# A change to a kernel

A Trainium2 kernel in raw Bass. Each change is traced through the code before it is run; then its result is given, and at the end why.

## The inputs

From the reference program:

~~~python
D_MODEL = 1024
BATCH = 1
SEQ = 512
DEPTH = 1
GRID_W = 64
CTX_LEN = 256
SSD_EXPAND = 2
D_INNER = SSD_EXPAND * D_MODEL
SSD_HEADDIM = 64
SSD_HEADS = D_INNER // SSD_HEADDIM
SSD_GROUPS = 4
SSD_STATE = 128
SSD_CONV = 5
SSD_CHUNK = 128
D_BC = SSD_GROUPS * SSD_STATE
D_XBC = D_INNER + 2 * D_BC
POOL_WINDOWS = (2, 4, 8, 16)
POOL_WIDTH = D_MODEL
POOL_GROUPS = len(POOL_WINDOWS)
POOL_GROUP_DIM = POOL_WIDTH // POOL_GROUPS
IN_SPLITS = (D_INNER, D_INNER + D_XBC, D_INNER + D_XBC + 2 * SSD_HEADS,
             D_INNER + D_XBC + 2 * SSD_HEADS + POOL_WIDTH)
IN_COLS = IN_SPLITS[-1] + 2 * D_MODEL
MOE_GROUPS = 4
MOE_EXPERTS_PER_GROUP = 8
MOE_EXPERTS = MOE_GROUPS * MOE_EXPERTS_PER_GROUP
MOE_TOP_K = 2
D_EXPERT = 512
MOE_BLOCK = 256
DEEPNORM_ALPHA = (2.0 * DEPTH) ** 0.25
DEEPNORM_BETA = (8.0 * DEPTH) ** -0.25
NORM_EPS = 1e-5
HEAD_DIM = 64
ATTN_HEADS = 8
ATTN_WIDTH = ATTN_HEADS * HEAD_DIM
ROPE_DIM = HEAD_DIM // 4
ROPE_THETA = 500000.0
HG_HEADS = 4
def setup_inputs(seed=0):
    out = dict(first_inputs(seed))
    for name, value in second_inputs(seed + 1).items():
        if name != "x":
            out[name + "_2"] = value
    return out
def setup_inputs(seed=0):
    import zlib
    import numpy as np
    out = dict(_drawn_inputs(seed))
    spreads = {}
    factors = {'ctx': 3.192,
     'conv_b': 4.468,
     'd_skip': 3.529,
     'b_router_group': 4.961,
     'b_router_expert': 6.749,
     'ffn1_norm_2': 5.463,
     'mix_norm_2': 3.493,
     'q_norm_2': 8.0,
     'k_norm_2': 8.0,
     'hg_out_norm_2': 7.486,
     'ffn2_norm_2': 7.761}
    for name, (base, spread) in spreads.items():
        noise = np.random.default_rng([zlib.crc32(name.encode()), seed]).standard_normal(out[name].shape)
        drawn = base * np.exp(spread * noise) if base else spread * noise
        out[name] = __import__('jax').numpy.asarray(drawn.astype(out[name].dtype))
    for name, factor in factors.items():
        out[name] = (out[name] * factor).astype(out[name].dtype)
    return out
~~~

## The kernel

This version passes the check below. Parts that the changes do not touch are left out, as marked.

~~~python
from contextlib import ExitStack
import numpy as np
import concourse.bass as bass
from concourse import mybir
F32 = mybir.dt.float32
FR = mybir.dt.float32r
I32 = mybir.dt.int32
U32 = mybir.dt.uint32
ALU = mybir.AluOpType
ACT = mybir.ActivationFunctionType
AX = mybir.AxisListType
ALPHA = 2.0 ** 0.25
# ... lines 13 to 16 left out
NPAIR = 4
NBLK = 32 + NOV
NRAW = 4
NMORE = 5
NHL = 5
# ... lines 22 to 61 left out
class Signal:
    def __init__(self, sem, counted, step=1):
        self.sem, self.counted, self.step = sem, counted, step
        self.n, self.at = 0, {}
    def next(self, key=None):
        self.n += self.step
        if key is not None:
            self.at[key] = self.n
        return self.sem, self.step
    def mark(self, key):
        self.at[key] = self.n
    def when(self, key):
        return self.sem, self.counted.get(key, 1)
    def now(self):
        return self.sem, self.n
class Engine:
    def __init__(self, e):
        self.e, self.passed = e, {}
    def wait_ge(self, sem, value):
        if value > self.passed.get(sem.name, 0):
            self.e.wait_ge(sem, value)
            self.passed[sem.name] = value
class Banks:
    def __init__(self, banks, counted):
        self.banks, self.counted = banks, counted
        self.free = [(i, None, None) for i in range(len(banks))]
        self.of = {}
    def take(self, pe, key):
        i, signal, done = self.free.pop(0)
        if signal is not None:
# ... lines 92 to 94 left out
    def give(self, key, signal, done):
        self.free.append((self.of[key], signal, done))
# ... lines 97 to 114 left out
class Plan:
    def __init__(self, events):
        self.keys = [(key, kind) for what, key, kind in events if what == "take"]
        self.slot, self.before, self.half, self.half_before = [], [], [], []
        self.taken, self.done, self.lends, self.backs = {}, {}, [], []
        self.index = {key: n for n, (key, _kind) in enumerate(self.keys)}
        self.raw_free, self.half_free = [(i, None) for i in range(NRAW)], [(i, None) for i in range(NHL)]
        self.split, self.at = 0, 0
        kinds = [what for what, _k, _r in events]
        held = kinds.index("hold") if "hold" in kinds else len(kinds)
        until_hold = kinds[:held].count("take")
        self.limit = until_hold
        self.slots_now = NRAW
        for e, (what, key, _kind) in enumerate(events):
            if what == "take":
                self.advance()
                self.at += 1
                self.advance()
                self.taken[key] = self.split
            elif what == "done":
                n = self.index[key]
                if self.keys[n][1] == "raw":
                    self.raw_free.append((self.slot[n], n))
                else:
                    self.half_free.append((self.half[n], n))
                self.advance()
                self.done[key] = self.split
            elif what == "hold":
                self.limit = len(self.keys)
                self.advance()
            elif what == "lend":
                self.lends.append(len(self.slot))
                self.slots_now = NRAW + NMORE * (len(self.backs) + 1)
                self.raw_free += [(NRAW + NMORE * len(self.backs) + i, None) for i in range(NMORE)]
                back = [w for w, _k, _r in events].index("back", e)
                self.limit = len([w for w, _k, _r in events[:back] if w == "take"])
            else:
                self.raw_free = [x for x in self.raw_free if x[0] < NRAW]
                self.slots_now = NRAW
                self.limit = until_hold
                self.advance()
                self.backs.append(self.split)
    def advance(self):
        while len(self.slot) < self.limit and self.raw_free:
            slot, before = self.raw_free.pop(0)
            self.slot.append(slot)
            self.before.append(before)
        while self.split < min(len(self.slot), self.at + AHEAD):
            n = self.split
            half, before = None, None
            if self.keys[n][1] != "raw":
                if not self.half_free:
                    break
                half, before = self.half_free.pop(0)
                if self.slot[n] < self.slots_now:
                    self.raw_free.append((self.slot[n], n))
            self.half.append(half)
# ... lines 172 to 178 stand in the diff
        for n in range(6 * len(small)):
# ... lines 180 to 192 stand in the diff
        for name, a in tiles:
            n = len(self.order)
            self.tile_of[(j, name, a)] = n
            if not self.small[j]:
                self.first[n] = len(self.part_of)
                self.part_of += [(n, 0), (n, 1)]
            self.order.append((j, name, a))
        self.group[(kind, j)] = len(self.ends)
        self.ends.append(len(self.part_of))
    def upto(self, kind, j):
        g = self.group[(kind, j)]
        return min(self.ends[g] + AHEAD, self.ends[min(g + 1, len(self.ends) - 1)])
    def raw(self, n):
        return self.slots[self.at[n]]
    def free(self, sp, n):
        if n in self.first:
            sp.wait_ge(*self.w_lo.when(self.first[n] + 1))
        elif n >= 0:
            sp.wait_ge(*self.pe_out.when(("tile", n)))
# ... lines 212 to 223 stand in the diff
        return self.halves[:, i, 0, :], self.halves[:, i, 1, :], self.raw(n)[:, 1024 * p:1024 * p + 1024], n
    def hi(self, act, end):
# ... lines 226 to 232 stand in the diff
            self.hi_made += 1
    def lo(self, dve, end):
        while self.lo_made < end:
            h = self.lo_made
            hi, lo, raw, _n = self.part(h)
            dve.wait_ge(*self.w_hi.when(h))
            self.nc.vector.tensor_tensor(lo, raw, hi.bitcast(F32), ALU.subtract).then_inc(*self.w_lo.next(h))
            self.lo_made += 1
    def split(self, pe, j, name, a, k):
        h = self.first[self.tile_of[(j, name, a // 2)]] + a % 2
        pe.wait_ge(*self.w_lo.when(h))
        hi, lo, _raw, _n = self.part(h)
# ... lines 245 to 251 stand in the diff
        self.kept = kept
        self.pe_out, self.dve_out, self.act_out = pe_out, dve_out, act_out
        self.gathered, self.scattered = gathered, scattered
class Tile:
    def __init__(self, n, key, hi, lo):
        self.n, self.key, self.hi, self.lo = n, key, hi, lo
class Weights:
    def __init__(self, nc, I, source, slots, halves, events, loads, w_hi, w_lo, pe_out):
        self.nc, self.I, self.source, self.slots, self.halves = nc, I, source, slots, halves
        self.loads, self.w_hi, self.w_lo, self.pe_out = loads, w_hi, w_lo, pe_out
        self.events, self.plan = [], Plan(events)
        self.n = self.loaded = self.hi_made = self.lo_made = 0
    def raw(self, slot, shape):
        w = shape[1] * shape[2]
        return self.slots[slot][:, 0:w].rearrange("p (a b) -> p a b", a=shape[1])
    def take(self, pe, *key, kind="split"):
        n = self.n
        self.n += 1
        self.events.append(("take", key, kind))
        slot, half = (self.plan.slot[n], self.plan.half[n]) if self.plan.keys else (0, 0)
        shape = resolve(self.I, key).shape
        w = shape[1] * shape[2]
        if kind == "raw":
            pe.wait_ge(*self.loads[slot].when(n))
            return Tile(n, key, self.raw(slot, shape), None)
        pe.wait_ge(*(self.w_hi if kind == "whole" else self.w_lo).when(n))
        return Tile(n, key, *(self.halves[:, half, j, 0:w].rearrange("p (a b) -> p a b", a=shape[1]) for j in range(2)))
    def done(self, tile):
        self.events.append(("done", tile.key, None))
        self.pe_out.mark(("used", tile.n))
    def lend(self):
        self.events.append(("lend", None, None))
    def take_back(self):
        self.events.append(("back", None, None))
    def hold(self):
        self.events.append(("hold", None, None))
    def number(self):
        plan = Plan(self.events)
        for n, (_key, kind) in enumerate(plan.keys):
            self.loads[plan.slot[n]].next(n)
            if kind != "raw":
                self.w_hi.next(n)
            if kind == "split":
                self.w_lo.next(n)
    def load(self, sp, end):
        plan = self.plan
        while self.loaded < min(end, len(plan.keys)):
            n = self.loaded
            key, slot, before = plan.keys[n][0], plan.slot[n], plan.before[n]
            if before is not None and plan.keys[before][1] == "raw":
                sp.wait_ge(*self.pe_out.when(("used", before)))
            elif before is not None:
                sp.wait_ge(*(self.w_hi if plan.keys[before][1] == "whole" else self.w_lo).when(before))
            source = self.source(key)
            self.nc.sync.dma_start(self.raw(slot, source.shape), source).then_inc(*self.loads[slot].next(n))
            self.loaded += 1
# ... lines 308 to 311 left out
    def views(self, n):
# ... lines 313 to 315 left out
        return self.halves[:, h, 0, 0:w], self.halves[:, h, 1, 0:w], self.slots[self.plan.slot[n]][:, 0:w]
# ... lines 317 to 324 left out
    def hi(self, act, *key, taken=False, itself=False):
        while self.hi_made < (self.upto(key) if itself else self.end(key, taken)):
            n = self.hi_made
            self.hi_made += 1
            if self.plan.keys[n][1] == "raw":
                continue
            hi, _lo, raw = self.views(n)
            act.wait_ge(*self.loads[self.plan.slot[n]].when(n))
            if self.plan.half_before[n] is not None:
                act.wait_ge(*self.pe_out.when(("used", self.plan.half_before[n])))
            self.nc.scalar.activation(hi, raw, ACT.Copy).then_inc(*self.w_hi.next(n))
    def lo(self, dve, *key, taken=False, itself=False):
        while self.lo_made < (self.upto(key) if itself else self.end(key, taken)):
            n = self.lo_made
            self.lo_made += 1
            if self.plan.keys[n][1] != "split":
                continue
            hi, lo, raw = self.views(n)
            dve.wait_ge(*self.w_hi.when(n))
            self.nc.vector.tensor_tensor(lo, raw, hi.bitcast(F32), ALU.subtract).then_inc(*self.w_lo.next(n))
def build(nc, I, outT, counted):
    first = counted is None
# ... lines 347 to 349 left out
    with ctx:
# ... lines 351 to 357 left out
        pe, dve, act, pool, sp = (Engine(e) for e in (nc.tensor, nc.vector, nc.scalar, nc.gpsimd, nc.sync))
        pe_out, dve_out, act_out, pool_out = (signal(n) for n in ("pe_out", "dve_out", "act_out", "pool_out"))
# ... lines 360 to 362 left out
        x_load = [signal(f"x_load{i}", 16) for i in range(8 + NPAIR)]
        x_hi, x_lo = signal("x_hi"), signal("x_lo")
# ... lines 365 to 378 left out
        at = [0]
        def place(name, shape, dt=F32, off=None):
            w = 1
            for x in shape[1:]:
                w *= x
            o_ = at[0] if off is None else off
            w = (w + 7) // 8 * 8
            if off is None:
                at[0] += w
            assert o_ + w <= WORDS, (name, o_ + w)
            return nc.alloc_sbuf_tensor_at(name, shape, dt, offset=base + 4 * o_)
        cur = [0]
        def here(name, shape, dt=F32):
            w = 1
            for x in shape[1:]:
                w *= x
            t_ = place(name, shape, dt, off=cur[0])
            cur[0] += (w + 7) // 8 * 8
            return t_
        def phase(start):
            cur[0] = start
# ... lines 400 to 407 left out
        raw = place("raw", [128, NRAW, 1024])
        HLB = place("HLB", [128, NHL, 2, 1024], FR)
        km = place("km", [128, NKM])
        pc = place("pc", [128, NPC])
        pr = place("pr", [128, NPR])
        HT_AT = at[0]
        HTh = place("HTh", [128, 8, 512], FR)
        HTl = place("HTl", [128, 8, 512], FR)
        mod = place("mod", [128, 48, 2])
        sm = place("sm", [128, 80])
        wk = place("wk", [128, 4, 2])
        gi = place("gi", [128, 4, 8], U32)
        vi = place("vi", [128, 4, 8], U32)
        eidi = place("eidi", [128, NOV + 1], I32)
        ix = place("ix", [128, 2, NBLK], U32)
        ixs = place("ixs", [128, 2, NBLK], U32)
        WROW, WROWS = (place("WROW" + p, [128, NBLK]) for p in ("", "S"))
        eids = place("eids", [128, 32], I32)
        SQ = place("SQ", [128, 512])
        RA = place("RA", [128, 512])
        TMP_AT = at[0]
        TMP = [place(f"tmp{i}", [128, 512]) for i in range(6)]
        DEC = at[0]
        dec = place("dec", [128, 6, 64])
        acs2 = place("acs2", [128, 4, 2, 64])
        acs = acs2[:, :, 0, :]
        src = place("src", [128, 4, 64])
        eacs = place("eacs", [128, 4, 64])
        tw = place("tw", [128, 4, 64])
        etot = place("etot", [128, 4, 64])
        cw = place("cw", [128, 2, 64])
        ats = place("ats", [128, 512], FR)
        oneh = place("oneh", [128, 64, 1], FR)
        DEC_END = at[0]
        W0 = at[0]
        XT = place("XT", [128, 8, 512])
        W1 = at[0]
# ... lines 445 to 459 left out
        CTt = here("CTt", [128, 512])
        Bt = here("Bt", [128, 4, 128])
        CBT = here("CBT", [128, 512])
        XC = here("XC", [128, 2, 512])
        Bc = here("Bc", [128, 2, 128])
        ST = [here(f"ST{d}", [128, 512]) for d in range(2)]
        XCW = here("XCW", [128, 2, 512])
        CA.append(here("CA2", [128, 776]))
        dg = here("dg", [128, 8])
        coef = here("coef", [128, 4, 8])
        FB = [here(f"FB{i}", [128, 512]) for i in range(2)]
        SC = here("SC", [128, 8, 32])
        assert cur[0] <= W0 + 4096 + 8192
        E4 = [[TMP[0], TMP[1]], [TMP[2], TMP[3]]]
        SE = [TMP[2], TMP[3]]
        DG = TMP[2]
        MROW = XCW[:, 0, :]
        TQ = [TMP[4], TMP[5]]
        ZB = [SQ2, RA]
        phase(W1)
        ACC = here("ACC", [128, 8, 512])
        AT = cur[0]
        YL_ = here("YL_", [128, 8, 512], FR)
        YH = here("YH", [128, 8, 512], FR)
        phase(W0)
        UU = [[here(f"U{i}{p}", [128, 4, 256], FR) for p in "hl"] for i in range(2)]
        phase(AT)
        YPh = here("YPh", [128, 8, 512], FR)
        YPl = here("YPl", [128, 8, 512], FR)
        DD = [[here(f"D{i}{p}", [128, 2, 512], FR) for p in "hl"] for i in range(2)]
        EARLY_YZ, SPARE = 6, 3
        phase(AT + 8192)
        YZB = [here(f"YZB{i}", [128, 512]) for i in range(EARLY_YZ)]
        phase(AT + 8192)
        YHs = here("YHs", [128, SPARE, 512], FR)
        YLs = here("YLs", [128, SPARE, 512], FR)
        phase(AT + 8192)
        MGs = here("MGs", [128, 4, 2, 512], FR)
        phase(AT)
        MGt = here("MGt", [128, 4, 2, 512], FR)
        MG = [(MGs if k < 4 else MGt)[:, k % 4, :, :] for k in range(8)]
        phase(W1 + 2048)
        HR = here("HR", [128, 4, 1024])
        rt = here("rt", [128, 5500])
        LGT = here("LGT", [36, 512])
        assert cur[0] <= AT + 8192
        phase(W1)
# ... lines 507 to 525 stand in the diff
        phase(W1)
        FAh = here("FAh", [128, 11, 512], FR)
        FAl = here("FAl", [128, 11, 512], FR)
        phase(W1)
        HV = here("HV", [128, 4, 512])
        MX = here("MX", [128, 8, 512])
        RST = here("RST", [128, 512])
        AT2 = cur[0]
        QT = here("QT", [128, 4, 512])
        KT = here("KT", [128, 4, 512])
        VV = here("VV", [128, 4, 512])
        AL = here("AL", [128, 1280])
        CS = here("CS", [128, 2, 512])
        PT = [here(f"PT{i}", [128, 4, 128]) for i in range(2)]
        MS = [here(f"ms{i}", [128, 8]) for i in range(3)]
        PB = [TMP[0], TMP[1], here("PB2", [128, 512])]
        AL_AT = [0, 128, 384, 768]
        phase(DEC)
        GG, EX, ATT, HGB = (here("hg" + n_, [128, 512])[:, :] for n_ in "abcd")
        RN = here("RN", [128, 512])
        assert cur[0] <= DEC_END
        phase(DEC)
        RC = here("RC", [128, 4, 512])
        assert cur[0] <= DEC_END
        phase(DEC)
        PICK = here("PICK", [128, 512], FR)
        YOh, YOl = (here("YO" + p, [128, 8, 128], FR) for p in "hl")
        assert cur[0] <= DEC_END
        phase(DEC)
        IDR = here("IDR", [128, 384], FR)
        SHIFT = [IDR[:, 128:384], IDR[:, 0:256]]
        ZZ = here("ZZ", [128, 8, 64])
        RR = here("RR", [128, 1024])
        MU_STD = here("MU_STD", [128, 512])
        assert cur[0] <= DEC_END
        QS = [EX, GG]
        QD, KD, KW, FF = TMP[2][:, :], TMP[3][:, :], TMP[4][:, :], TMP[5][:, :]
        KWT = RA[:, :].rearrange("p (t n) -> p t n", t=4)
        REC = SQ[:, :]
        SS = [CS[:, i // 4, (i % 4) * 128:(i % 4 + 1) * 128] for i in range(8)]
        phase(AT2)
        MXh = here("MXh", [128, 8, 512], FR)
        MXl = here("MXl", [128, 8, 512], FR)
        ro = [0]
        def rc(*shape):
            w = 1
            for x in shape:
                w *= x
            v = rt[:, ro[0]:ro[0] + w]
            ro[0] += w
            assert ro[0] <= 5500
# ... lines 577 to 626 left out
        ring = Weights(nc, I, lambda k: resolve(I, k),
                       [raw[:, i, :] for i in range(NRAW)] + [early[:, i, :] for i in range(NMORE)], HLB,
# ... lines 629 to 646 left out
        def pe_modulation(blocks):
# ... lines 648 to 657 left out
            for b in blocks:
                bank = psum.take(pe, ("mrow", b))
                pe.wait_ge(*act_out.when("silu"))
                for a in range(4):
                    w = ring.take(pe, "wada", b, a, kind="raw")
# ... lines 663 to 680 left out
        def pe_start():
# ... lines 682 to 684 left out
            for q in range(FIRST):
                first_tiles.append(ring.take(pe, "wz", q))
# ... lines 687 to 701 left out
        def pe_modulation_later():
            for b in range(4, 12):
                bank = psum.take(pe, ("mrow", b))
                for a in range(4):
                    w = ring.take(pe, "wada", b, a, kind="raw")
# ... lines 707 to 769 left out
        PLACE = {xc: n % 3 for n, xc in enumerate(xc for order in ORDER for _kind, xc in order)}
# ... lines 771 to 780 left out
        def pe_scan(gap):
# ... lines 782 to 828 left out
            for g in range(4):
                made = []
                for kind, xc in ORDER[g]:
# ... lines 832 to 843 left out
                    made.append((kind, xc))
# ... lines 845 to 869 left out
                for step in range(4):
                    cs_ = (step, 3 - step)
                    for d in range(2):
                        bank = psum.take(pe, ("off", g, step, d))
# ... lines 874 to 877 left out
                        mm(bank[:, :], CTt[:, cols(cs_[d])], ST[d][:, :], start=True, stop=True).then_inc(
                            *pe_out.next(("off", g, step, d)))
# ... lines 880 to 890 left out
                    for d in range(2):
                        psum.give(("off", g, step, d), dve_out, ("tq", g, step, d))
# ... lines 893 to 907 left out
                pe_out.mark(("scanned", g))
# ... lines 909 to 917 left out
        def pe_branches(gating):
            pe_out.mark("scan")
# ... lines 920 to 939 left out
            for s_ in range(5):
                if s_ < 4:
                    g = s_
                    U = UU[g % 2]
                    ws = [ring.take(pe, "pm", g, a, kind="whole") for a in range(2)]
# ... lines 945 to 989 left out
            for c in range(8):
# ... lines 991 to 996 left out
                if c == 2:
                    raw_wr = ring.take(pe, "wr", 1, kind="raw")
# ... lines 999 to 1035 left out
        def pe_router():
            def rows(i, q):
                bank = psum.take(pe, ("hr", i, q))
                pe.wait_ge(*dve_out.when("shifts"))
                for k in range(4):
                    for part in (HTh, HTl):
                        pair = bank[:, 256 * (k // 2):256 * (k // 2) + 256]
                        ins = mm(pair, part[:, 4 * q + k, cols(i)], SHIFT[k % 2], start=(k == 0 and part is HTh), stop=False)
# ... lines 1044 to 1089 left out
            pe_out.mark("offset")
# ... lines 1091 to 1114 left out
        def pe_weight_row():
# ... lines 1116 to 1121 left out
            pe_out.mark("routed")
        def first_ranks(p):
            return km[:, KM["ident"] + 64 * (p % 2):KM["ident"] + 64 * (p % 2) + 32]
        def pe_slots():
            bank = psum.take(pe, "slots")
# ... lines 1127 to 1130 left out
            ins.then_inc(*pe_out.next("slots"))
            psum.give("slots", dve_out, "ixs")
# ... lines 1133 to 1139 left out
        def pe_experts(tiles, psum, S, blocks):
            def turn_in(j):
                i = j % 2
                for q in range(1 if tiles.small[j] else 2):
# ... lines 1144 to 1148 left out
                    psum.give(("xg", j, q), S.act_out if tiles.small[j] else S.dve_out, ("xg", j, q))
            def gate_up(j):
                for name in ("eg", "eu"):
                    bank = psum.take(pe, (name, j))
                    for a in range(4):
# ... lines 1154 to 1161 left out
                        S.pe_out.mark(("part", h))
                        if S.kept and j == 0 and name == "eg" and a == 1:
                            pe_weight_row()
                            pe_slots()
                psum.give(("eg", j), S.act_out, ("silu", j))
                psum.give(("eu", j), S.dve_out, ("g", j))
            def small_gate_up(j):
                pe.wait_ge(*S.act_out.when(("xg", j, 0)))
                bank = psum.take(pe, ("gu", j))
                for a in range(2):
                    n0, gate = tiles.whole(pe, j, "eg", a, 4)
                    n1, up = tiles.whole(pe, j, "eu", a, 4)
# ... lines 1174 to 1180 left out
                    ins.then_inc(*S.pe_out.next(("eg" if a == 0 else "eu", j, 3)))
                    S.pe_out.mark(("tile", n0))
                    S.pe_out.mark(("tile", n1))
                psum.give(("gu", j), S.dve_out, ("g", j))
            def turn_mid(j):
                bank = psum.take(pe, ("gt", j))
                pe.wait_ge(*S.dve_out.when(("g", j)))
                for k in range(2 if tiles.small[j] else 4):
                    ins = transpose(bank[:, cols(k)], GT[:, cols(k)], K("ident"))
                ins.then_inc(*S.pe_out.next(("gt", j)))
                psum.give(("gt", j), S.act_out if tiles.small[j] else S.dve_out, ("gt", j))
            def down(j):
                pe.wait_ge(*S.dve_out.when(("gt", j)))
                bs = [psum.take(pe, ("yo", j, n)) for n in range(2)]
                for k in range(4):
# ... lines 1196 to 1201 left out
                    S.pe_out.mark(("part", h))
                for n in range(2):
                    psum.give(("yo", j, n), S.dve_out if S.kept == j else S.act_out, ("yo", j, n))
            def small_down(j):
                pe.wait_ge(*S.act_out.when(("gt", j)))
                bank = psum.take(pe, ("yo", j, 1))
                for a in range(2):
                    n_, w = tiles.whole(pe, j, "ed", a, 2)
                    for kk in range(2):
                        k = 2 * a + kk
                        g = GTs[:, k % 2, 64 * (k // 2):64 * (k // 2) + 64]
# ... lines 1213 to 1215 left out
                    S.pe_out.mark(("tile", n_))
# ... lines 1217 to 1219 left out
            for j in range(len(blocks)):
                (small_gate_up if tiles.small[j] else gate_up)(j)
# ... lines 1222 to 1225 left out
                if j:
                    (small_down if tiles.small[j - 1] else down)(j - 1)
# ... lines 1228 to 1284 left out
        def pe_ffn_first(name, w1, w3, between):
            tiles = [(w_, f) for f in range(2) for w_ in (w1, w3)]
            ws = []
            for n, (w_, f) in enumerate(tiles):
                w = ring.take(pe, w_, f)
                ws.append(w)
# ... lines 1291 to 1303 left out
        def pe_ffn(name, w1, w3, w2, between=None):
# ... lines 1305 to 1307 left out
            for half in range(2):
# ... lines 1309 to 1333 left out
                if half == 0:
                    pe_out.mark(("down", name))
# ... lines 1336 to 1398 left out
        def pe_out_early():
            ws = []
            for c in range(EARLY_OUT):
                w = ring.take(pe, "wo2", c)
                ws.append(w)
# ... lines 1404 to 1471 left out
        def pe_mix():
            pe_out.mark("mix")
# ... lines 1474 to 1517 left out
            pe_out.mark("mixed")
# ... lines 1519 to 1548 left out
        def act_fill():
# ... lines 1550 to 1563 left out
            for s in spilled:
                s.mark("all")
# ... lines 1566 to 1640 left out
        def act_scan(gap):
# ... lines 1642 to 1686 left out
            chunks = [xc for order in ORDER for _kind, xc in order]
            for g in range(4):
                made = []
                for kind, xc in ORDER[g]:
# ... lines 1691 to 1708 left out
                    made.append((kind, xc))
# ... lines 1710 to 1856 left out
        def act_router():
# ... lines 1858 to 1864 left out
            for q in range(2):
# ... lines 1866 to 1871 left out
                if q == 0:
                    act.wait_ge(*dve_out.when("wt"))
                    activation(wt[:, :, 0:5], wt[:, :, 0:5], ACT.Exp).then_inc(*act_out.next("w"))
                    act_out.mark("routed")
# ... lines 1876 to 1880 left out
        def act_experts(tiles, psum, S, blocks):
            def turn_in(j):
                if j:
                    act.wait_ge(*S.pe_out.when(("eu", j - 1, 3)))
                if tiles.small[j]:
# ... lines 1886 to 1895 left out
            def last(j):
# ... lines 1897 to 1899 left out
                if tiles.small[j]:
# ... lines 1901 to 1920 left out
            for j in range(len(blocks)):
                tiles.hi(act, tiles.upto("gu", j))
# ... lines 1923 to 1927 left out
                if tiles.small[j]:
                    act.wait_ge(*S.pe_out.when(("eu", j, 3)))
                    activation(GT[:, 0:256], psum[("gu", j)][:, 0:256], ACT.Silu).then_inc(*S.act_out.next(("silu", j)))
                else:
                    act.wait_ge(*S.pe_out.when(("eg", j, 3)))
                    activation(GT[:, :], psum[("eg", j)][:, :], ACT.Silu).then_inc(*S.act_out.next(("silu", j)))
# ... lines 1934 to 1944 left out
                if tiles.small[j]:
                    activation(GTs, psum[("gt", j)][:, 0:256].rearrange("p (k n) -> p k n", k=2), ACT.Copy).then_inc(
# ... lines 1947 to 2145 left out
        def rest(out, whole, hi, key):
            tensor_tensor(out, whole, hi.bitcast(F32), ALU.subtract).then_inc(*dve_out.next(key))
# ... lines 2148 to 2195 left out
        def dve_start():
            nc.vector.memset(SC[:, :, :], 0.0).then_inc(*dve_out.next("sc0"))
            dve.wait_ge(*params_in.when("pc"))
            def rows(x, j, h, l, moved, key, ks):
                for k in list(ks) + [None]:
                    if k is not None:
                        tensor_scalar(x[:, k, :], x[:, k, :], mod[:, 8 + k, j:j + 1], mod[:, k, j:j + 1], ALU.mult,
                                      ALU.add).then_inc(*dve_out.next((moved, k)))
                    if k != ks[0]:
                        b = ks[-1] if k is None else k - 1
# ... lines 2206 to 2244 left out
        def dve_scan(gap):
# ... lines 2246 to 2314 left out
            chunks = [(kind, xc) for order in ORDER for kind, xc in order]
            for g in range(4):
                made = []
                for kind, xc in ORDER[g]:
# ... lines 2319 to 2324 left out
                    elif m > 2:
                        had, before = chunks[m - 3]
                        if had != "c":
                            dve.wait_ge(*pe_out.when(("turnc", before)))
                        if had != "x":
                            dve.wait_ge(*pool_out.when((had + "t", before % 4)))
# ... lines 2331 to 2342 left out
                    made.append((kind, xc))
# ... lines 2344 to 2378 left out
                for step in range(4):
                    cs_ = (step, 3 - step)
                    if step < 3:
# ... lines 2382 to 2386 left out
                        for d in range(2):
                            dve.wait_ge(*pe_out.when(("off", g, step, d)))
# ... lines 2389 to 2398 left out
                    for d in range(2):
                        dve.wait_ge(*pe_out.when(("off", g, step, d)))
                        if step:
                            dve.wait_ge(*pool_out.when(("y", g, step - 1, d)))
                        tensor_tensor(r8(TQ[d][:, :]), r8(psum[("off", g, step, d)][:, :]),
# ... lines 2404 to 2407 left out
                for h in range(8):
# ... lines 2409 to 2415 left out
                    if g == 3 and h in (3, 5, 7):
                        dve.wait_ge(*pe_out.when(("off", 3, 3, 1)))
# ... lines 2418 to 2420 left out
                dve_out.mark(("y", g))
                dve_out.mark(("scanned", g))
# ... lines 2423 to 2568 left out
        def dve_router():
# ... lines 2570 to 2746 left out
            dve_out.mark("routed")
# ... lines 2748 to 2750 left out
        def dve_slots():
            dve.wait_ge(*pe_out.when("slots"))
            tensor_scalar(ixf, psum["slots"][:, 64:64 + 2 * NBLK].rearrange("p (a n) -> p a n", a=2), 2.0, K("half", 1),
# ... lines 2754 to 2759 left out
        def dve_experts(tiles, psum, S, blocks):
            def turn_in(j):
                if tiles.small[j]:
# ... lines 2763 to 2768 left out
            def last(j):
# ... lines 2770 to 2773 left out
                tiles.free(dve, tiles.last_in[11])
# ... lines 2775 to 2791 left out
            for j in range(len(blocks)):
                tiles.lo(dve, tiles.upto("gu", j))
# ... lines 2794 to 2796 left out
                dve.wait_ge(*S.pe_out.when(("eu", j, 3)))
                if tiles.small[j]:
                    tensor_tensor(GT[:, 0:256], GT[:, 0:256], psum[("gu", j)][:, 256:512], ALU.mult).then_inc(
                        *S.dve_out.next(("g", j)))
                else:
                    tensor_tensor(GT[:, :], GT[:, :], psum[("eu", j)][:, :], ALU.mult).then_inc(*S.dve_out.next(("g", j)))
# ... lines 2803 to 2813 left out
                if not tiles.small[j]:
# ... lines 2815 to 2818 left out
        def dve_combine():
# ... lines 2820 to 2822 left out
            def both(i):
# ... lines 2824 to 2847 left out
            def remainder(t, *ks):
                for k in ks:
# ... lines 2850 to 2853 left out
                    dve_out.mark(("n1", k))
            ring.lo(dve, "f11", 0, itself=True)
            both(0)
            ring.lo(dve, "f13", 0, itself=True)
            both(1)
# ... lines 2859 to 2862 left out
            both(2)
            moe(0, 3)
            both(3)
# ... lines 2866 to 3029 left out
        def dve_mix():
# ... lines 3031 to 3060 left out
            for n in range(34):
# ... lines 3062 to 3075 left out
                if 0 <= n - 1 < 32:
# ... lines 3077 to 3084 left out
                    if m == 0:
                        ring.lo(dve, "w2i", 1, 1)
                        nc.vector.memset(SS[0], 0.0).then_inc(*dve_out.next())
                        for h in range(4):
                            dve_out.mark(("carried", h, 0))
# ... lines 3090 to 3126 left out
        def pool_scan():
            pool.wait_ge(*dve_out.when("sq0"))
            gating = iter(())
            for g in range(4):
# ... lines 3131 to 3155 left out
                pool_out.mark(("scanned", g))
# ... lines 3157 to 3163 left out
        def pool_branches(gating):
# ... lines 3165 to 3228 left out
            pool_out.mark("routed")
        def pool_experts(tiles, S, blocks):
            def gather(j):
                i, b = j % 2, blocks[j][0]
                if j > 1:
                    pool.wait_ge(*S.pe_out.when(("xg", j - 2, 0 if tiles.small[j - 2] else 1)))
                if tiles.small[j]:
# ... lines 3236 to 3243 left out
            def scatter(j):
# ... lines 3245 to 3248 left out
                if tiles.small[j]:
# ... lines 3250 to 3269 left out
            for j in range(len(blocks)):
                if j + 2 < len(blocks):
                    if j + 2 == S.kept:
                        pool.wait_ge(*S.pe_out.when(("xg", j, 0 if tiles.small[j] else 1)))
# ... lines 3274 to 3296 left out
        def pool_mix():
            pool.wait_ge(*pe_out.when("mix"))
            pool.wait_ge(*dve_out.when(("nm", 7)))
            pool.wait_ge(*act_out.when(("nm", 7)))
            nc.gpsimd.dma_start(CS[:, :, :], I["cs"]).then_inc(*tables_in.next("cs"))
            nc.gpsimd.dma_start(AL[:, :], I["al"]).then_inc(*tables_in.next("al"))
            nc.gpsimd.dma_start(RST[:, :], I["rst"]).then_inc(*tables_in.next("rst"))
            for m in range(8):
                n = TMP[2 + m % 2][:, :]
                pool.wait_ge(*dve_out.when(("qkn", m)))
                pool.wait_ge(*tables_in.when("rst"))
                pool.wait_ge(*pool_out.now())
                nc.gpsimd.tensor_tensor(TMP[4][:, :], n, CS[:, 0, :], ALU.mult).then_inc(*pool_out.next(("rot", m)))
                pool.wait_ge(*pool_out.now())
                pool.wait_ge(*dve_out.when(("swap", m)))
                nc.gpsimd.tensor_tensor((QT if m < 4 else KT)[:, m % 4, :], TMP[4][:, :], n, ALU.add).then_inc(
                    *pool_out.next(("qk", m)))
        def gaps(filler, later):
            def gap(n, more=False, between=None):
                if more:
                    next(later, None)
                if between:
                    between()
                for _i in range(n):
                    next(filler, None)
                if more:
                    next(later, None)
            return gap
        nc.sync.dma_start(pc[:, :], I["pc"]).then_inc(*params_in.next("pc"))
        act_start()
        ring.lend()
        pe_start()
        dve_start()
        fillers = pe_fill(), act_fill(), dve_fill()
        laters = pe_modulation_later(), act_modulation_later(), dve_modulation_later()
        gatings = [scan(gaps(filler, later)) for scan, filler, later in
                   zip((pe_scan, act_scan, dve_scan), fillers, laters)]
        gatings.append(pool_scan())
        for filler in fillers + laters:
            for _f in filler:
                pass
        found = {}
        def weights(j, name, a):
            if j < 2:
                w = I[name][j]
            else:
                if j not in found:
# ... lines 3344 to 3356 stand in the diff
        pool_branches(gatings[3])
        ring.load(sp, ring.start_of("f11", 0))
        sp.wait_ge(*w_lo.when(ring.start_of("wo", 7)))
        sp.wait_ge(*w_lo.when(ring.start_of("wr", 0)))
        sp.wait_ge(*pe_out.when(("used", ring.start_of("wr", 1))))
        tiles.load(sp, 2)
        sp.wait_ge(*pe_out.when(("used", ring.start_of("wo", 7))))
        tiles.load(sp, 4)
        sp.wait_ge(*pe_out.when(("square", 1)))
        sp.wait_ge(*act_out.when("std"))
        tiles.load(sp, 5)
        sp.wait_ge(*pe_out.when(("rows", 0)))
        tiles.load(sp, 7)
        sp.wait_ge(*pe_out.when(("rows", 1)))
        tiles.load(sp, 9)
        sp.wait_ge(*pe_out.when("offset"))
        tiles.load(sp, 10)
        pe_router()
        act_router()
        dve_router()
        pool.wait_ge(*dve_out.when("ix"))
        pool.wait_ge(*pe_out.when(("xg", 0, 1)))
        pool.wait_ge(*h2_out.when(("rows", 1)))
        tiles.load(sp, 12)
        sp.wait_ge(*pe_out.when("routed"))
        sp.wait_ge(*act_out.when("routed"))
        S = Signals(pe_out, dve_out, act_out, gathered, scattered, kept=31)
        blocks = [(e, e) for e in range(32)]
        sp.wait_ge(*dve_out.when("ixs"))
        tiles.load(sp)
        pe_experts(tiles, psum, S, blocks)
        act_experts(tiles, psum, S, blocks)
        dve_experts(tiles, psum, S, blocks)
        pool_experts(tiles, S, blocks)
        for s in (pe_out, dve_out, act_out):
            s.mark("experts")
        engines = (pe, dve, act, pool, sp)
        for e in engines:
            e.wait_ge(*dve_out.when("eid"))
        nov = nc.values_load(eidi[0:1, NOV:NOV + 1], min_val=0, max_val=NOV)
        passed = [dict(e.passed) for e in engines]
        with nc.If(nov > 0):
            o_pe, o_dve, o_act, o_hi, o_lo = (signal("o_" + n) for n in ("pe", "dve", "act", "hi", "lo"))
            o_load = [signal(f"o_load{i}", 16) for i in range(2)]
            S = Signals(o_pe, o_dve, o_act, [signal(f"o_gathered{i}", 16) for i in range(2)], signal("o_scattered", 16))
            for e in engines:
                for s in (pe_out, dve_out, act_out):
# ... lines 3404 to 3411 left out
            tiles2 = ExpertTiles(nc, [False] * NOV, theirs, raw_pairs, 3 * NOV * [0, 1], HLB, o_load, o_hi, o_lo, o_pe)
            psum2 = Banks([psum.banks[i] for i, _s, _d in psum.free], counted.get("o_banks", {}))
# ... lines 3414 to 3425 left out
        for i in (0, 1, 4):
            tiles.free(sp, tiles.last_in[i])
        ring.hold()
        ring.load(sp, ring.start_of("f11", 0) + NRAW)
        sp.wait_ge(*pe_out.when(("eu", 31, 3)))
# ... lines 3431 to 3456 left out
        if first:
            ring.number()
        table = {name: s.at for name, s in made.items()}
        table.update(tiles=ring.events, banks=psum.of, o_banks=psum2.of)
        assert first or table == counted, [n for n in table if table[n] != counted[n]]
        return table
def program(nc, arrays, counted):
    aps = {n: nc.dram_tensor("in_" + n, a.shape, F32, kind="ExternalInput").ap() for n, a in arrays.items()}
# ... lines 3465 to 3541 left out
def _lay_out(x):
    a = {k: np.asarray(v) for k, v in x.items()}
# ... lines 3544 to 3557 left out
    r = {
# ... lines 3559 to 3567 left out
        "eg": _parts(a["w_expert_gate"][0]), "eu": _parts(a["w_expert_up"][0]), "ed": _parts(a["w_expert_down"][0]),
# ... lines 3569 to 3573 left out
    r.update(_constants())
    return r
def kernel(**inputs):
# ... lines 3577 to 3582 left out
    r = _run(nc, [{"in_" + k: v for k, v in arrays.items()}], core_ids=[0])
    y = r.results[0]["out_x"]
    return np.ascontiguousarray(y.transpose(2, 1, 0).reshape(1, 512, 1024))
~~~

## The check

Each version is built for the chip and then run in the instruction-level simulator with its race detector on. The run must end, and the outputs must be finite and agree with the reference within bounds. A version can fail by a data race, a semaphore race, a deadlock, NaN or inf, wrong values, a read of memory that it has not written, or a refusal by the build. The simulator fills memory that was never written with NaN and refuses most reads of bytes that still belong to an earlier tile. The race detector takes semaphore waits and drains, with what follows from them, as order. Queue order serves between TensorE's matmuls and transposes, except in the row-tile case below; on another engine it does not order a compute instruction's write after an earlier compute instruction's read, whatever the distance. It also counts as data races, when nothing orders them, two engines on one PSUM bank and 32-partition quadrant, reads included; two matmuls from different row tiles of one tiling mode into one bank and quadrant; and two Pool instructions in which different Q7 cores both read or both write the same 16 partitions, the cores being counted from each operand's start partition. A wait on an engine's compute instruction covers its earlier compute instructions. Most reads of SBUF or PSUM bytes last written under another tensor's name are refused, padding included.

## Change 1, to the kernel above

~~~diff
--- before.py
+++ after.py
@@ -172,7 +172,7 @@
             self.half_before.append(before)
             self.split += 1
 class ExpertTiles:
-    def __init__(self, nc, small, source, slots, at, halves, loads, hi_made, lo_made, pe_out):
+    def __init__(self, nc, small, source, slots, at, halves, loads, hi_made, lo_made, pe_out, whole=None):
         self.nc, self.small, self.source, self.slots, self.halves = nc, small, source, slots, halves
         self.loads, self.w_hi, self.w_lo, self.pe_out = loads, hi_made, lo_made, pe_out
         self.at, self.before, had = at, [], {}
@@ -180,13 +180,13 @@
             self.before.append(had.get(self.at[n], -1))
             had[self.at[n]] = n
         self.last_in = had
+        self.matrices, self.load_of = whole or (lambda n: None), {}
         self.order, self.tile_of, self.first, self.part_of, self.ends, self.group = [], {}, {}, [], [], {}
         self.loaded = self.hi_made = self.lo_made = 0
         n = len(small)
         for j in range(n + 1):
             if j < n:
-                self.add(j, "gu", [("eg", 0), ("eu", 0), ("eg", 1), ("eu", 1)] if small[j]
-                         else [("eg", 0), ("eg", 1), ("eu", 0), ("eu", 1)])
+                self.add(j, "gu", [("eg", 0), ("eg", 1), ("eu", 0), ("eu", 1)])
             if j:
                 self.add(j - 1, "down", [("ed", 0), ("ed", 1)])
     def add(self, j, kind, tiles):
@@ -212,12 +212,22 @@
     def load(self, sp, end=None):
         while self.loaded < (len(self.order) if end is None else end):
             n = self.loaded
+            both = self.matrices(n)
             self.free(sp, self.before[n])
-            source = self.source(*self.order[n])
+            if both is not None:
+                self.free(sp, self.before[n + 1])
+            j, name, a = self.order[n]
+            source = self.source(j, name, a if both is None else None)
             k = source.shape[1]
-            self.nc.sync.dma_start(self.raw(n).rearrange("p (k n) -> p k n", k=k), source).then_inc(
-                *self.loads[self.at[n]].next(n))
-            self.loaded += 1
+            out = self.raw(n) if both is None else both
+            landed = self.loads[self.at[n]]
+            self.nc.sync.dma_start(out.rearrange("p (k n) -> p k n", k=k), source).then_inc(*landed.next(n))
+            if both is not None:
+                landed.mark(n + 1)
+            self.loaded += 1 if both is None else 2
+    def landed(self, n):
+        first = n - 1 if n and self.matrices(n - 1) is not None else n
+        return self.loads[self.at[first]].when(n)
     def part(self, h):
         n, p = self.part_of[h]
         i = h % NHL
@@ -226,7 +236,7 @@
         while self.hi_made < end:
             h = self.hi_made
             hi, _lo, raw, n = self.part(h)
-            act.wait_ge(*self.loads[self.at[n]].when(n))
+            act.wait_ge(*self.landed(n))
             if h >= NHL:
                 act.wait_ge(*self.pe_out.when(("part", h - NHL)))
             self.nc.scalar.activation(hi, raw, ACT.Copy).then_inc(*self.w_hi.next(h))
@@ -245,7 +255,7 @@
         return h, hi.rearrange("p (k n) -> p k n", k=k), lo.rearrange("p (k n) -> p k n", k=k)
     def whole(self, pe, j, name, a, k):
         n = self.tile_of[(j, name, a)]
-        pe.wait_ge(*self.loads[self.at[n]].when(n))
+        pe.wait_ge(*self.landed(n))
         return n, self.raw(n).rearrange("p (k n) -> p k n", k=k)
 class Signals:
     def __init__(self, pe_out, dve_out, act_out, gathered, scattered, kept=None):
@@ -507,19 +517,20 @@
         XGh, XGl = (here("XG" + p, [128, 8, 128], FR) for p in "hl")
         XG = [here(f"XG{i}", [128, 1024]) for i in range(2)]
         YO = [here(f"YO{i}", [128, 1024]) for i in range(2)]
-        pairs = [here("pair2", [128, 2048])]
-        EARLY_YI = cur[0]
+        EARLY_YI = cur[0] + 2048
+        matrix = {4: here("matrix4", [128, 4096])[:, :]}
+        GTS_AT = cur[0] + 512
         GT = here("GT", [128, 512])
         GTh, GTl = (here("GT" + p, [128, 4, 128], FR) for p in "hl")
-        pairs.append(here("pair3", [128, 2048]))
         assert cur[0] <= AT + 8192
         phase(AT + 8192)
-        pairs = [here(f"pair{i}", [128, 2048]) for i in range(2)] + pairs
+        matrix[0] = raw[:, 0:4, :].rearrange("p a b -> p (a b)")
+        matrix[2] = here("matrix2", [128, 4096])[:, :]
+        for i, off in ((6, HT_AT), (8, HT_AT + 4096), (10, TMP_AT + 1024)):
+            matrix[i] = place(f"matrix{i}", [128, 4096], off=off)[:, :]
+        assert DEC == TMP_AT + 3072
         XGs = place("XGs", [128, 4, 128], off=W1)[:, :, :]
-        GTs = place("GTs", [128, 2, 128], off=EARLY_YI + 512)[:, :, :]
-        ht_pairs = [place(f"ht_pair{i}", [128, 2048], off=HT_AT + 2048 * i) for i in range(4)]
-        tmp_pair = place("tmp_pair", [128, 2048], off=TMP_AT + 1024)
-        dec_pair = place("dec_pair", [128, 2048], off=DEC)
+        GTs = place("GTs", [128, 2, 128], off=GTS_AT)[:, :, :]
         phase(W1)
         YI = here("YI", [128, 4, 2, 1024])
         assert cur[0] == EARLY_YI
@@ -3344,13 +3355,17 @@
                     sp.wait_ge(*dve_out.when("eids"))
                     found[j] = nc.sync.value_load(eids[0:1, j:j + 1], min_val=0, max_val=31)
                 w = I[name][bass.ds(found[j], 1)].rearrange("e p k n -> p (e k) n")
+            if a is None:
+                return w
             return w[:, 2 * a:2 * a + 2, :] if name == "ed" else w[:, 4 * a:4 * a + 4, :]
-        others_at = [2, 3, 10, 6, 8, 7, 9, 11]
+        others_at = [2, 3, 6, 7, 8, 9, 10, 11]
+        def whole(n):
+            return matrix[at[n]] if 10 <= n < 186 and n % 2 == 0 else None
+        at = [0, 1, 2, 3, 10, 6, 8, 7, 9, 11, *12 * [0, 1, 4, 5, *others_at], *4 * [4, 5, 0, 1, *others_at]]
         raw_pairs = [raw[:, 2 * i:2 * i + 2, :].rearrange("p a b -> p (a b)") for i in range(2)]
         tiles = ExpertTiles(nc, [j > 1 and j % 2 == 0 for j in range(32)], weights,
-                            raw_pairs + [p[:, :] for p in pairs + ht_pairs + [tmp_pair, dec_pair]],
-                            [0, 1, *others_at, *12 * [0, 1, 4, 5, *others_at], *4 * [4, 5, 0, 1, *others_at]],
-                            HLB, x_load, x_hi, x_lo, pe_out)
+                            [matrix[i // 2 * 2][:, 2048 * (i % 2):2048 * (i % 2) + 2048] for i in range(12)],
+                            at, HLB, x_load, x_hi, x_lo, pe_out, whole)
         pe_branches(gatings[0])
         act_branches(gatings[1])
         dve_branches(gatings[2])
~~~

### Trace

1. Hunks, in the diff's order.
   - `ExpertTiles.__init__` takes `whole`, kept as `self.matrices`; small experts now order their tiles eg0, eg1, eu0, eu1.
   - `load` may issue one DMA for tiles n and n+1 on `loads[at[n]]`.
   - The new `landed(n)` is used by `hi` and by `whole`.
   - Layout: `pair2` and `pair3` become `matrix4`. `GT`, `GTh`, `GTl` and `GTs` move. `matrix2`, `matrix6`, `matrix8` and `matrix10` replace the other pairs, and `matrix[0]` views `raw`.
   - `weights` accepts `a=None`; `others_at`, `at` and the slot list change.

2. Do two neighbouring tiles always form one matrix? `add` gives gu0 = 0..3, gu1 = 4..7, down0 = 8,9, gu2 = 10..13, down1 = 14,15, and in general gu j = 6j-2..6j+1 and down(j-1) = 6j+2, 6j+3. Every even n starts a name with a=0, and n+1 is the same name with a=1. n=10 is (2,eg,0) and 11 is (2,eg,1). n=184 is (31,eg,0). The old small order would have broken this; the changed `add` line repairs it. n=186 to 191 load singly.

3. Do the slots match the matrices? The first ten slots are 0,1,2,3,10,6,8,7,9,11, equal to the old ones. From 10 the cycle is 0,1,4,5,2,3,6,7,8,9,10,11. Even n therefore gives 0,4,2,6,8,10, all keys of `matrix`, and n+1 takes the next slot. The list is 10+144+48 = 202 long and 192 are used, as before. From 154 the cycle starts 4,5,0,1; its last entries are 178:4, 180:0, 182:2, 184:6, 186:8, 187:9, 188:10, 189:11, 190:4, 191:5. Both halves agree with the list `matrix[i // 2 * 2][:, 2048 * (i % 2):...]`.

4. Sizes. A gate half is four rows of 512, or 2048 words; the whole is eight rows, or 4096. A down matrix is four rows of 1024, also 4096. `source.shape[1]` is 8 or 4, and `out.rearrange` splits 4096 evenly. Half a=1 of the source is rows 4..7 (or 2..3), landing at word 2048, where slot n+1 begins. The destination is dense with partitions in dim 0, as the Trainium skill's DMA page asks. The runs are far fewer than its 65,535 descriptors per engine.

5. Is a slot overwritten while read? `load` calls `self.free(sp, self.before[n])` and, for a matrix, the same for n+1. At n=10 it waits for tiles 0 and 1. At n=12 both are -1. At n=16 it waits for 5 and 7, at n=18 for 6 and 8, at n=20 for 4 and 9. In the middle, n=154 waits for 144 and 145. At the end, 190 waits for 178 and 191 for 179. Non-small tiles wait for the second half's `w_lo`; that subtraction reads raw after `hi` did. Small tiles wait for the PE mark `("tile", n)`. All closed.

6. Could the pair wait cycle? The newest tile waited for is about ten tiles back and already loaded by an earlier DMA. `tiles.load(sp, 10)` ends exactly at 10, and `load(sp, 12)` issues one DMA and ends at 12. For n=14 the source is `I["ed"][1]`, with no register. No step requires a later load, so no deadlock follows.

7. Semaphores. For n=10 the DMA adds 16 to `x_load[0]`; `next(10)` and `mark(11)` record the same value. `landed(11)` tests `matrices(10)`, finds it and waits on `loads[at[10]]`, key 11. `landed(12)` tests `whole(11)`, which is odd and gives None, so it uses its own. `landed(186)` tests `whole(185)`, None. `landed(187)` tests `whole(186)`, None because 186 is outside the range. Could two DMAs in flight share one semaphore? Each next load on it waits for the previous occupant of that slot to be consumed, and the consumer had waited for the full count. `x_load[5]` is first used by 191. `tiles2` passes no `whole`, so it keeps single loads.

8. Layout totals. From W1: XGh and XGl 2048 words, XG 2048, YO 2048, so `matrix4` is W1+6144..10240. `EARLY_YI` is cur+2048 before it, W1+8192, equal to the end of the 8192-word `YI`; the assertion holds. GT is 10240..10752, GTh and GTl end at 11776, and the limit AT+8192 is W1+12288. `GTS_AT` is GT+512, so GTs still lies on GTh. `matrix10` is TMP_AT+1024..5120, and DEC = TMP_AT+3072 because six tmp tiles are 512 each. Every half keeps its former address except slot 5.

9. Names. Each expert slot is written and read as one tensor: `matrix2` to `matrix10`, or `raw` for slots 0 and 1. `tiles2` and the ring use `raw` too. No read of another name's bytes appears.

10. Does the moved GT meet router data? `rt` spans W1+6144..11644, so old GT lay at rt words 2048..2560 and new GT lies at 4096..4608. Slot 5 now takes rt words 2048..4096, but its first load, n=12, follows the waits on PE and ACT "routed" and DVE "ixs". GT's first write is ACT's Silu for expert 0, after PE `("eg", 0, 3)`. PE issues `pe_weight_row()` and `pe_slots()` after part a=1, before that increment, so PE's reads there are covered. `dve_slots` writes and reads `ixf` after "slots", and the Silu is not printed as waiting for "ixs". If `ixf` lay in rt 4096..4608 and no left-out wait ordered the two, that would be a race. The `rc` allocations are left out, so this stays a possibility and no finding.

11. Do the changed last users matter? Slots 0, 1, 4 and 11 keep last tiles 180, 181, 190 and 189, so the frees on `last_in[0]`, `[1]`, `[4]` and `[11]` name the same numbers. Tiles 180 and 181 are now eu30, both marked by `small_gate_up`. Slot 10's last tile moves from 184 to 188, read by `small_down(30)` after gate 31. `dve_experts`' `last` waits for 189, which covers 188. The lines behind `sp.wait_ge(*pe_out.when(("eu", 31, 3)))` are left out; a write into TMP[2..5] there that only this wait guards would be unsafe, but none is printed. Slots 6 to 9 now finish by eu31, earlier than before for slot 9.

12. Weighing. Pairing, frees, counts, shapes and addresses all close on printed lines. The riskiest new access is the second half of a matrix, for example tile 11 read by `tiles.whole`; it is closed by `mark(n + 1)` with `landed`, and its overwrite by `self.free(sp, self.before[n + 1])`. Two possible data races remain on unprinted lines: the new GT against DVE's slot arithmetic, and slot 10's later last use. Neither is shown, so the forecast is a pass.

Verdict before the run: it passes the check (chance of passing: 75 in 100).

### Result

The version passed the check. It also gave the right result on a Trainium2 chip.

## Why change 1 passed

A near version read memory that it had not written, or went out of bounds:

~~~text
RuntimeError: Attempt to read data for sbuf tensor pair2_146 (id: 104) accessed memory that's potentially conflicting with
  - matrix4_161 (line 399, 
~~~

From that version to this one:

~~~diff
--- before.py
+++ after.py
@@ -518,8 +518,6 @@
         XG = [here(f"XG{i}", [128, 1024]) for i in range(2)]
         YO = [here(f"YO{i}", [128, 1024]) for i in range(2)]
-        MATRIX_AT = {4: cur[0]}
-        pairs = [here("pair2", [128, 2048])]
-        EARLY_YI = cur[0]
-        pairs.append(here("pair3", [128, 2048]))
+        EARLY_YI = cur[0] + 2048
+        matrix = {4: here("matrix4", [128, 4096])[:, :]}
         GTS_AT = cur[0] + 512
         GT = here("GT", [128, 512])
@@ -527,14 +525,11 @@
         assert cur[0] <= AT + 8192
         phase(AT + 8192)
-        MATRIX_AT.update({2: cur[0], 6: HT_AT, 8: HT_AT + 4096, 10: TMP_AT + 1024})
-        pairs = [here(f"pair{i}", [128, 2048]) for i in range(2)] + pairs
+        matrix[0] = raw[:, 0:4, :].rearrange("p a b -> p (a b)")
+        matrix[2] = here("matrix2", [128, 4096])[:, :]
+        for i, off in ((6, HT_AT), (8, HT_AT + 4096), (10, TMP_AT + 1024)):
+            matrix[i] = place(f"matrix{i}", [128, 4096], off=off)[:, :]
+        assert DEC == TMP_AT + 3072
         XGs = place("XGs", [128, 4, 128], off=W1)[:, :, :]
         GTs = place("GTs", [128, 2, 128], off=GTS_AT)[:, :, :]
-        ht_pairs = [place(f"ht_pair{i}", [128, 2048], off=HT_AT + 2048 * i) for i in range(4)]
-        tmp_pair = place("tmp_pair", [128, 2048], off=TMP_AT + 1024)
-        dec_pair = place("dec_pair", [128, 2048], off=DEC)
-        assert DEC == TMP_AT + 3072
-        matrix = {i: place(f"matrix{i}", [128, 4096], off=off)[:, :] for i, off in MATRIX_AT.items()}
-        matrix[0] = raw[:, 0:4, :].rearrange("p a b -> p (a b)")
         phase(W1)
         YI = here("YI", [128, 4, 2, 1024])
@@ -3370,5 +3365,5 @@
         raw_pairs = [raw[:, 2 * i:2 * i + 2, :].rearrange("p a b -> p (a b)") for i in range(2)]
         tiles = ExpertTiles(nc, [j > 1 and j % 2 == 0 for j in range(32)], weights,
-                            raw_pairs + [p[:, :] for p in pairs + ht_pairs + [tmp_pair, dec_pair]],
+                            [matrix[i // 2 * 2][:, 2048 * (i % 2):2048 * (i % 2) + 2048] for i in range(12)],
                             at, HLB, x_load, x_hi, x_lo, pe_out, whole)
         pe_branches(gatings[0])
~~~

The change loads two tiles under one name and reads them back through slot views, so the two names must agree. Here they do. `matrix[4]` is `here("matrix4", [128, 4096])`, `load` writes it as `both`, and `raw(n)` reads `matrix[i // 2 * 2][:, 2048 * (i % 2):2048 * (i % 2) + 2048]`, a slice of the same tensor.

The near version placed `matrix4` over the bytes of `pair2` and kept `raw_pairs + [p[:, :] for p in pairs + ht_pairs + [tmp_pair, dec_pair]]` as the slot list. The address was right, but the DMA wrote `matrix4` and the read named `pair2`. The message names both tensors. The deciding rule is the check's own: most reads of bytes last written under another tensor's name are refused.

The read is likely that of tile 12, the first paired load into slot 4. Tile 10, the earlier pair, lands in `raw`, whose slot views carry that name in both versions. The near version used the same bytes, so its fault is likely one for the checker only; it was not run on a chip.

The rest holds too. Tile n+1 is covered by `landed.mark(n + 1)`, its slot by `self.free(sp, self.before[n + 1])`, and the pairing by the one tile order eg0, eg1, eu0, eu1.

The trace in hindsight. Step 9 decided it: "Each expert slot is written and read as one tensor" is what the near version lacked. The closing step gave the riskiest place as the second half of a matrix, which steps 5 and 7 do close.

The tile numbers, slots, predecessors and word offsets of steps 2 to 11 recount the same.

Steps 10 and 11 rested on left-out lines: where `ixf` lies in `rt`, and what is written to TMP after `("eu", 31, 3)`. The race detector's pass settles both doubts for the simulated run. The right result on the chip is consistent with that but does not itself prove an order.

To carry over. When a DMA is widened over neighbouring buffers, check that every later read goes through a view of the same tensor the DMA wrote; most reads of an equal address under another name are refused by this checker.
